# A change to a kernel

A Trainium2 kernel in raw Bass. Each change is traced through the code before it is run; then its result is given, and at the end why.

## The inputs

From the reference program:

~~~python
D_MODEL = 1024
BATCH = 1
SEQ = 512
DEPTH = 1
MEM_LEN = 256
MLA_HEADS = 8
QK_NOPE = 64
QK_ROPE = 32
V_HEAD = 64
Q_LORA = 256
KV_LORA = 256
ROPE_THETA = 10000.0
Q_BLOCK = 128
S5_GROUP_CH = 16
S5_WIDTH = 512
S5_GROUPS = S5_WIDTH // S5_GROUP_CH
S5_STATE = 64
DT_MIN = 1e-3
DT_MAX = 1e-1
XATTN_HEADS = 4
XATTN_HEAD_DIM = 128
N_EXPERTS = 64
TOP_K = 8
N_EXPERT_GROUPS = 8
TOPK_GROUPS = 4
EXPERT_FF = 256
SHARED_FF = 256
ROUTED_SCALE = 2.5
MOE_BLOCK = 128
LN_EPS = 1e-5
RMS_EPS = 1e-6
DEEPNORM_ALPHA = (2.0 * DEPTH) ** 0.25
DEEPNORM_BETA = (8.0 * DEPTH) ** -0.25
IN_SIZES = (Q_LORA, KV_LORA, QK_ROPE, S5_WIDTH, D_MODEL, D_MODEL)
IN_WIDTH = sum(IN_SIZES)
IN_OFFSETS = tuple(int(v) for v in np.cumsum(IN_SIZES)[:-1])
_first_inputs = first_inputs
_narrow_inputs = first_inputs
D_MIX = D_MODEL
D_A = D_MIX // 2
D_B = D_MIX - D_A
HEAD_DIM = 64
H_A = D_A // HEAD_DIM
H_B = D_B // HEAD_DIM
N_KV = 2
GQA = H_B // N_KV
D_KV = N_KV * HEAD_DIM
CHUNK = 128
N_GATES = 3
def setup_inputs(seed=0):
    out = dict(first_inputs(seed))
    for name, value in second_inputs(seed + 1).items():
        if name != "x":
            out[name + "_2"] = value
    return out
def setup_inputs(seed=0):
    import zlib
    import numpy as np
    out = dict(_drawn_inputs(seed))
    spreads = {}
    factors = {}
    for name, (base, spread) in spreads.items():
        noise = np.random.default_rng([zlib.crc32(name.encode()), seed]).standard_normal(out[name].shape)
        drawn = base * np.exp(spread * noise) if base else spread * noise
        out[name] = __import__('jax').numpy.asarray(drawn.astype(out[name].dtype))
    for name, factor in factors.items():
        out[name] = (out[name] * factor).astype(out[name].dtype)
    return out
~~~

## The kernel

This version passes the check below. Parts that the changes do not touch are left out, as marked.

~~~python
from contextlib import ExitStack
import numpy as np
import concourse.bass as bass
from concourse import mybir
F32 = mybir.dt.float32
I32 = mybir.dt.int32
U32 = mybir.dt.uint32
ALU = mybir.AluOpType
ACT = mybir.ActivationFunctionType
AX = mybir.AxisListType.X
P = 128
T = 512
NT = T // P
D = 1024
KD = D // P
NMEM = 256
H1, NOPE, ROPE = 8, 64, 32
# ... lines 18 to 72 left out
class Plan:
    def __init__(self, order, banks):
        self.n, self.read, self.by, self.where, self.before = {}, {}, {}, {}, {}
# ... lines 76 to 101 left out
        return [(w, i) for w, i, _ in self.order[:n - 1] if self.where[w, i] == bank][-1]
    def full(self, name, i):
# ... lines 104 to 111 stand in the diff
    def s5_in(i):
        add("s5r", i, "dve")
        add("s5i", i, "dve")
    def s5_out(i):
        if i % 4 == 3:
            add("s5y", i // 4, "dve")
    for i in range(4):
        add("u", i, "act")
    for t in range(NT):
        add("hqkv", t, "act")
        s5_in(t)
# ... lines 123 to 128 stand in the diff
        add("q", h, "dve")
        if h % 3 == 0:
            s5_in(4 + h // 3)
        if h % 3 == 1:
            s5_out(2 + h // 3)
    for c in range(4):
        add("kn", c, "act")
    s5_in(7)
# ... lines 137 to 163 stand in the diff
        add("mix", i, "dve")
    for h in range(XH):
# ... lines 166 to 258 left out
            add("fd", 2 * DOWN_PARTS.index(p) + t, "act" if p == "p1" else "dve")
    return o
# ... lines 261 to 276 stand in the diff
    p += [("mix", k, ("mix", 7)) for k in range(8)]
    p += [("kx", h, ("kx", h)) for h in range(4)]
# ... lines 279 to 299 left out
def host_stream(w):
# ... lines 301 to 323 left out
    krope = np.concatenate([kr, kr, ks, ks], 1)
    qh = []
    for h in range(H1):
# ... lines 327 to 329 left out
    ukv = w_ukv.reshape(256, H1, 128)
# ... lines 331 to 344 left out
    make = {
        "u": lambda i: a_panel(w_in, 544 + i * P), "hqkv": lambda i: two(w_in, i, 0),
        "krope": lambda i: a_panel(krope, 0), "q": lambda i: pair(qh, i, 4), "kn": lambda i: pair(kn, i, 4),
        "v": lambda i: two(vv, 0, 0), "gm": lambda i: a_panel(w_in, gmla0 + i * P),
        "ym": lambda i: pair(w["w_mla_o"][0], i, 2), "gs": lambda i: a_panel(w_in, gs50 + i * P),
# ... lines 350 to 444 left out
def build(nc, a, out, scratch):
    plan = Plan(psum_order(), 8)
    with ExitStack() as ctx:
# ... lines 448 to 452 left out
        def tile(name, i):
            return bank[plan.where[name, i]]
        slab1, slab2, slab3, slab4 = [sb(f"slab{i}", 4096) for i in range(1, 5)]
        slab6, slab7, slab8, slab9 = [sb(f"slab{i}", 2048) for i in range(6, 10)]
        work = sb("work", 6656)
# ... lines 458 to 474 left out
        def fm(slab, k, at=0):
            return slab[:, at + k * T:at + (k + 1) * T]
# ... lines 477 to 485 left out
        xT = slab1
        qhat, khat = slab2, slab3
        hq = work[:, 0:2048].rearrange("p (t n) -> p t n", t=4)
        hT = work[:, 2048:4096]
        v_tok = slab6[:, :].rearrange("p (t n) -> p t n", t=4)
        oT = slab7
        rope_k, krope, krope_t = slab7[:, 0:512], slab7[:, 512:1024], slab7[:, 1024:1536]
        s5tmp = slab7[:, 1536:2048]
        uT = slab8
        yT = slab9
# ... lines 496 to 507 left out
        def probs(v, qt, w=None):
            w = (qt + 1) * P if w is None else w
            at = (v % 2) * 1280 + pofs[qt]
            return work[:, at:at + w]
        def probsT(v):
# ... lines 513 to 519 stand in the diff
        kxT = slab8[:, 0:1024].rearrange("p (h n) -> p h n", h=4)
        vx = slab8[:, 1024:2048].rearrange("p (t n) -> p t n", t=2)
        x1T, xqT, oxT, x2, x2T = slab1, slab7, slab9, slab4, slab2
# ... lines 523 to 530 left out
        def xprobs(h, qt):
            at = (h % 2) * 1280 + qt * 256
            return work[:, at:at + 256]
        rt_at = [0]
        def rt(n):
# ... lines 536 to 538 left out
            return work[:, at:at + n]
# ... lines 540 to 546 left out
        sd_w = work[:, 4608:6656]
# ... lines 548 to 559 left out
        gsilu = [slab9[0:CAP, 512 * b:512 * b + FF] for b in range(2)]
        hid = [slab9[0:CAP, 512 * b + FF:512 * b + 2 * FF] for b in range(2)]
        hidT = [slab9[:, 1024 + 256 * b:1024 + 256 * b + 2 * CAP] for b in range(2)]
        gu_w = [ring[:, 0:4096], ring[:, 4096:8192], slab1[:, :], slab2[:, :]]
        dn_w = [ring[:, 8192:10240], ring[:, 10240:12288], slab3[:, 0:2048], slab3[:, 2048:4096]]
        SLOT_HOME = {0: "work", 1: "ring_lo", 2: "ring_hi", 3: "slab1", 4: "work", 5: "slab2", 6: "slab1", 7: "ring_lo"}
        homes = {"work": work[:, 0:4096], "ring_lo": ring[:, 0:4096], "ring_hi": ring[:, 4096:8192], "slab1": slab1[:, :], "slab2": slab2[:, :]}
        yslot = {k: [homes[h][:, t * D:(t + 1) * D] for t in range(NT)] for k, h in SLOT_HOME.items()}
        nth_use = {k: sum(SLOT_HOME[j] == h for j in range(k + 1)) for k, h in SLOT_HOME.items()}
        diag = {5: [s5x[:, 2048 + t * P:2048 + (t + 1) * P] for t in range(NT)],
                4: [s5x[:, 2560 + t * P:2560 + (t + 1) * P] for t in range(NT)],
                7: [work[:, 4096 + t * P:4096 + (t + 1) * P] for t in range(NT)]}
# ... lines 572 to 576 left out
        wsT = work[:, 0:1024].rearrange("p (h n) -> p h n", h=8)
# ... lines 578 to 583 left out
        aT = slab9
# ... lines 585 to 590 left out
        bsq = slab9
# ... lines 592 to 596 left out
        def nsa_p(w, j, q, k0=0, k1=None):
            at = (w % 2) * 2560
            return work[:, at + tri_at(j, q, k0):at + tri_at(j, q, q + 1 if k1 is None else k1)]
# ... lines 600 to 608 left out
        tb1, tb2, tb3, tb4 = [blocks(work[:, 1024 * i:1024 * i + 1024]) for i in range(4)]
# ... lines 610 to 612 left out
        def kept(n, i):
            at = 4096 + 1024 * (n % 2) + 256 * i
            return work[:, at:at + 256]
# ... lines 616 to 621 left out
        UNITS = FT
# ... lines 623 to 638 left out
        xb, yb = g_blocks(xT, (0, 2048), 4), g_blocks(yT, (0, 1024), 2)
# ... lines 640 to 696 left out
        tiny = sm(8)
        psum_full = sem("psum_full")
        act_evac = sem("act_evac")
        dve_evac = sem("dve_evac")
# ... lines 701 to 712 left out
        merged_ready = sem("merged_ready")
# ... lines 714 to 739 left out
        sums_ready, t_ready, gate_ready, actf_ready = sem("sums_ready"), sem("t_ready"), sem("gate_ready"), sem("actf_ready")
# ... lines 741 to 757 left out
        def _(sp):
# ... lines 759 to 777 left out
            for j in range(2):
                sp.dma_start(xT[:, 2048 * j:2048 * (j + 1)], a["x_fm"][:, 2048 * j:2048 * (j + 1)]).then_inc(in_x[j], 16)
# ... lines 780 to 868 left out
        def _(pe):
            closed = [0]
            def free(name, i):
                key = plan.before[name, i]
                if key:
                    pe.wait_ge(act_evac if plan.by[key] == "act" else dve_evac, plan.done(*key))
# ... lines 875 to 878 left out
            def evac(name, i):
                pe.wait_ge(act_evac if plan.by[name, i] == "act" else dve_evac, plan.done(name, i))
            def need(what, i):
                n = panel_at[what, i]
                pe.wait_ge(landed[slot(n)], 16 * uses(n))
            def product(name, i, lhs, rhs, dst=None, new=True, last=True):
                if new:
                    free(name, i)
                dst = tile(name, i)[:, :] if dst is None else dst
                for k in range(len(lhs)):
                    mm = nc.tensor.matmul(dst, lhs[k], rhs[k], start=(k == 0), stop=(k == len(lhs) - 1))
                if last:
                    close(mm, name, i)
                return mm
# ... lines 893 to 897 left out
            def mcols(what, i, kn, at=0):
                p = panel(what, i)
                return [p[:, (at + k) * P:(at + k + 1) * P] for k in range(kn)]
            def s5_in(i):
                r = slice(32 * (i % 4), 32 * (i % 4) + 32)
                for name, m in (("s5r", b_re), ("s5i", b_im)):
                    product(name, i, [m[r, i // 4, :]], [fm(uT, i // 4)[r, :]])
            def s5_out(i):
                if i % 4 == 0:
                    free("s5y", i // 4)
                pe.wait_ge(s5_x, i + 1)
                r = slice(32 * (i % 4), 32 * (i % 4) + 32)
                dst = tile("s5y", i // 4)[r, :]
                nc.tensor.matmul(dst, c_re[:, i, :], s5xr[i % 2], start=True, stop=False)
                mm = nc.tensor.matmul(dst, c_im[:, i, :], s5xi[i % 2], start=False, stop=True)
                if i % 4 == 3:
                    close(mm, "s5y", i // 4)
                else:
                    mm.then_inc(s5_used, 1)
            def nsa_scores(w, m):
                i, br, q, j = w // 2, w % 2, m // 2, m % 2
                r = slice(64 * j, 64 * j + 64)
                product("s2", 8 * w + m, [fm(q2T, i)[r, q * P:(q + 1) * P]], [(ksT, kwT)[br][r, 0:(q + 1) * P]],
# ... lines 921 to 948 left out
            for i in range(4):
                need("u", i)
                free("u", i)
                w = mcols("u", i, KD)
                for k in range(KD):
                    if i == 0 and k % 4 == 0:
                        pe.wait_ge(in_x[k // 4], 16)
                    mm = nc.tensor.matmul(tile("u", i)[:, :], w[k], fm(xT, k), start=(k == 0), stop=(k == KD - 1))
                close(mm, "u", i)
            for t in range(NT):
                if t == 0:
                    for k in range(4):
                        need("hqkv", k)
                product("hqkv", t, [fm(xT, k)[:, t * P:(t + 1) * P] for k in range(KD)],
# ... lines 963 to 967 left out
                s5_in(t)
            s5_out(0)
# ... lines 970 to 975 stand in the diff
            for h in range(H1):
                if h == 0:
                    evac("hT", 1)
                if h % 4 == 0:
                    need("q", h // 4)
                product("q", h, mcols("q", h // 4, 2, 2 * (h % 4)), [fm(hT, k) for k in range(2)])
                if h % 3 == 0:
                    s5_in(4 + h // 3)
                if h % 3 == 1:
                    s5_out(2 + h // 3)
            need("kn", 0)
            evac("hT", 3)
            for c in range(4):
                product("kn", c, mcols("kn", 0, 2, 2 * c), [fm(hT, 2 + k) for k in range(2)])
            s5_in(7)
            s5_out(5)
            need("v", 0)
# ... lines 993 to 1002 stand in the diff
                    pe.wait_ge(khat_ready, h // 4 + 1)
                    for qt in range(NT):
# ... lines 1005 to 1010 left out
                if h >= 2:
# ... lines 1012 to 1017 left out
                    for k in range(NT):
# ... lines 1019 to 1043 stand in the diff
                    key = plan.last_before("memT" if n == 0 else "kc", i)
                    pe.wait_ge(act_evac if plan.by[key] == "act" else dve_evac, plan.done(*key))
# ... lines 1046 to 1070 left out
            for n in range(G_UNITS):
                q, kind = n // 3, n % 3
                if kind < 2:
                    for m in (2 * q, 2 * q + 1):
                        need(("gs", "glu")[kind], m)
# ... lines 1076 to 1080 left out
                    g_unit(n, 2, g_weights(n), lambda i: g_sums(n, i), yb, yt, 4)
                if n >= G_UNITS - 4:
# ... lines 1083 to 1089 stand in the diff
                    for k in range(KD):
                        need("mix", k)
                product("mix", i, [fm(merged, k)[:, t * P:(t + 1) * P] for k in range(KD)],
                        [panel("mix", k)[:, half * 512:half * 512 + 512] for k in range(KD)])
            for h in range(XH):
                need("kx", h)
                if h == 0:
                    evac("memT", 3)
                product("kx", h, mcols("kx", h, KD), [memT[:, k * 256:(k + 1) * 256] for k in range(KD)],
                        tile("kx", h)[:, 0:256])
            for t in range(2):
                if t == 0:
                    for k in range(4):
                        need("vx", k)
                product("vx", t, [memT[:, k * 256 + t * P:k * 256 + (t + 1) * P] for k in range(KD)],
# ... lines 1105 to 1108 left out
            for h in range(XH):
                need("xq", h)
# ... lines 1111 to 1113 left out
                product("xq", h, mcols("xq", h, KD), [fm(x1T, k) for k in range(KD)])
            for h in range(XH + 2):
                if h < XH:
                    evac("xq", h)
                    evac("kx", h)
                    for qt in range(NT):
                        product("xs", 4 * h + qt, [fm(xqT, h)[:, qt * P:(qt + 1) * P]], [kxT[:, h, :]],
                                tile("xs", 4 * h + qt)[:, 0:256])
                if h >= 2:
# ... lines 1123 to 1126 left out
                    product("xo", g, [vx[:, k, g * P:(g + 1) * P] for k in range(2)],
# ... lines 1128 to 1134 left out
            for i in range(8):
                t, half = i // 2, i % 2
                if i == 0:
                    for k in range(4):
                        need("xa", k)
                product("xa", i, [fm(oxT, k)[:, t * P:(t + 1) * P] for k in range(4)],
# ... lines 1141 to 1177 left out
            for c in range(2):
                for name in ("sg", "su"):
                    need(name, c)
                    free(name, c)
                    w = mcols(name, c, KD)
# ... lines 1183 to 1316 left out
            for i in range(8):
                t, half = i // 2, i % 2
                if i == 0:
                    for k in range(KD):
                        need("uv", k)
                if half == 0:
                    evac("hT2", 2 * t + 1)
                product("uv", i, [fm(h2T, k)[:, t * P:(t + 1) * P] for k in range(KD)],
# ... lines 1325 to 1327 left out
            for z, c in ((0, None), (None, 0), (1, None), (2, None), (None, 1)):
                if z is None:
                    need("kc", c)
                    product("kc", c, mcols("kc", c, KD), [fm(h2T, k) for k in range(KD)])
# ... lines 1332 to 1337 left out
            for t in range(NT):
                if t == 0:
                    for k in range(4):
                        need("vs", k)
                product("vs", t, [fm(h2T, k)[:, t * P:(t + 1) * P] for k in range(KD)],
# ... lines 1343 to 1345 left out
            for h in range(8):
                product("sv", h, [wsT[:, h, :]], [vg[:, :, 64 * h:64 * h + 64]],
                        tile("sv", h)[:, 0:256].rearrange("p (c d) -> p c d", c=4))
            evac("kc", 1)
            for what, name, x, j0 in (("w1k", "ck", kcA, 0), ("w1v", "ck", vcA, 2)):
                for k in range(4):
                    need(what, k)
# ... lines 1353 to 1386 left out
            for k in range(4):
                need("woa", k)
            evac("aT", 3)
            for i in range(8):
                t, half = i // 2, i % 2
                product("woa", i, [fm(aT, k)[:, t * P:(t + 1) * P] for k in range(4)],
                        [panel("woa", k)[:, half * 512:half * 512 + 512] for k in range(4)])
            for qt in range(NT):
# ... lines 1395 to 1401 stand in the diff
                nsa_scores(0, m)
            for w in range(NW + 2):
# ... lines 1404 to 1438 left out
            for i in range(8):
                t, half = i // 2, i % 2
                if i == 0:
                    for k in range(4):
                        need("wob", k)
                product("wob", i, [fm(bT, k)[:, t * P:(t + 1) * P] for k in range(4)],
# ... lines 1445 to 1485 left out
            for n in range(2):
                name = ("fg", "fu")[n]
                need(name, 0)
                need(name, 1)
# ... lines 1490 to 1505 left out
            for n in range(2, UNITS):
                name, j = ("fg", "fu")[n % 2], n // 2
                need(name, 2 * j)
                need(name, 2 * j + 1)
# ... lines 1510 to 1519 left out
            def plain_steps(k):
                need("fd", 2 * k)
# ... lines 1522 to 1550 left out
            for k in range(KH):
                for t in range(2):
                    down_step("p5", t, k, s1_at(k)[:, t * P:(t + 1) * P], t1_at(k))
                if k % 2 == 0:
                    need("fb", k // 2)
# ... lines 1556 to 1563 left out
        def _(act):
            def full(name, i):
                act.wait_ge(psum_full, plan.full(name, i))
            def copy(name, i, dst, src, scale=1.0):
                full(name, i)
                nc.scalar.activation(dst, src, ACT.Copy, scale=scale).then_inc(act_evac, 1)
# ... lines 1570 to 1575 left out
            def s5_tables(i):
                act.wait_ge(s5_frac, i + 1)
                if i >= 2:
                    act.wait_ge(s5_x, i - 1)
                c, s = s5cos[i % 2], s5sin[i % 2]
                nc.scalar.activation(c, s5f, ACT.Abs).then_inc(act_step, 1)
                astep[0] += 1
                nc.scalar.activation(s, s5f, ACT.Sin, scale=SIN_SCALE)
                act.wait_ge(act_step, astep[0])
                nc.scalar.activation(c, c, ACT.Sin, scale=-SIN_SCALE, bias=half_pi).then_inc(s5_tab, 1)
                if i + 1 < NST:
                    s5_rounds(i + 1)
            astep = [0]
            def exp(name, n, m, dst, width, freed):
# ... lines 1590 to 1592 left out
                nc.scalar.activation(dst, tile(name, n)[:, 0:width], ACT.Exp, bias=nmax[:, m % 4:m % 4 + 1],
                                     accum_out=rsum[:, m % 4:m % 4 + 1]).then_inc(act_evac, 1)
# ... lines 1595 to 1614 left out
            s5_tables(0)
            for i in range(4):
                copy("u", i, fm(uT, i), tile("u", i)[:, :])
            for t in range(NT):
                copy("hqkv", t, hq[:, t, :], tile("hqkv", t)[:, :])
                act.wait_ge(act_evac, plan.done("hqkv", t))
                for b in range(2):
                    nc.scalar.activation(fm(hT, 2 * (t % 2) + b)[:, 0:256], hq[:, t, 256 * b:256 * b + 256], ACT.Square,
                                         accum_out=sumsq[:, 2 * t + b:2 * t + b + 1]).then_inc(sumsq_ready, 1)
# ... lines 1624 to 1629 stand in the diff
            for i in range(4, 7):
                s5_tables(i)
            act.wait_ge(krope_ready, 1)
            for i in range(2):
                dst = khat[64:128, 4 * i * T:4 * (i + 1) * T].rearrange("p (h n) -> p h n", h=4)
                nc.scalar.activation(dst, krope[64:128, :].unsqueeze(1).broadcast_to([64, 4, T]), ACT.Copy).then_inc(khat_ready, 1)
            for c in range(4):
                full("kn", c)
                nc.scalar.activation(fm(khat, 2 * c)[0:64, :], tile("kn", c)[0:64, :], ACT.Copy)
                nc.scalar.activation(fm(khat, 2 * c + 1)[0:64, :], tile("kn", c)[64:128, :], ACT.Copy).then_inc(act_evac, 1)
# ... lines 1640 to 1650 stand in the diff
                            ("pt", 4 * (h - 2) + qt) if h >= 2 else None)
                if h >= 2:
# ... lines 1653 to 1658 stand in the diff
                        full("pt", 4 * g + qt)
                        if g >= 2:
                            full("o", g - 2)
                        nc.scalar.activation(probsT(g)[:, 0:qt + 1, qt * P:(qt + 1) * P],
                                             tile("pt", 4 * g + qt)[:, 0:(qt + 1) * P].rearrange("p (k n) -> p k n", n=P),
                                             ACT.Copy).then_inc(act_evac, 1)
# ... lines 1665 to 1682 stand in the diff
            for t in range(2):
                act.dma_start(memtok[t], a["mem"][t * P:(t + 1) * P, :]).then_inc(in_mem, 16)
# ... lines 1685 to 1688 left out
            for n in range(G_UNITS):
# ... lines 1690 to 1693 left out
                if n % 3 < 2:
                    act.wait_ge(unit_read, 7 * n + 7)
                    x = g_out(n)
                    nc.scalar.activation(x, x, ACT.Sigmoid).then_inc(gate_ready, 1)
                if n >= G_UNITS - 4:
# ... lines 1699 to 1704 left out
                    i.then_inc(act_evac, 1)
            for h in range(XH):
                copy("kx", h, kxT[:, h, :], tile("kx", h)[:, 0:256])
            for t in range(2):
                copy("vx", t, vx[:, t, :], tile("vx", t)[:, :])
            for c in range(1, KD, 2):
                copy("x1T", c, fm(x1T, c), tile("x1T", c)[:, :])
# ... lines 1712 to 1714 left out
            for h in range(XH):
                copy("xq", h, fm(xqT, h), tile("xq", h)[:, :], XD ** -0.5)
            for h in range(XH + 2):
# ... lines 1718 to 1721 left out
                if h >= 2:
                    copy("xo", h - 2, fm(oxT, h - 2), tile("xo", h - 2)[:, :])
                if 1 <= h <= XH:
                    g = h - 1
                    for qt in (1, 3):
# ... lines 1727 to 1729 left out
                        nc.scalar.activation(probsT(g)[:, 0:2, qt * P:(qt + 1) * P],
                                             tile("xpt", 4 * g + qt)[:, 0:256].rearrange("p (k n) -> p k n", n=P),
                                             ACT.Copy).then_inc(act_evac, 1)
            for c in range(1, KD, 2):
                full("x2T", c)
                nc.scalar.activation(fm(x2T, c), tile("x2T", c)[:, :], ACT.Identity, scale=col("ln2_g", c),
                                     bias=col("ln2_b", c)).then_inc(act_evac, 1)
            act.wait_ge(lg_parts, 1)
            copy("lgT", 0, lgT, tile("lgT", 0)[:, :])
            full("lg", 0)
            nc.scalar.activation(score, tile("lg", 0)[:, 0:256], ACT.Sigmoid).then_inc(act_evac, 1)
# ... lines 1741 to 1743 left out
            for c in range(2):
                full("sg", c)
                nc.scalar.activation(shsig[c], tile("sg", c)[:, :], ACT.Silu).then_inc(act_evac, 1)
# ... lines 1747 to 1835 left out
            def tile_turned(t):
                for h in range(2):
# ... lines 1838 to 1842 left out
                    i.then_inc(act_evac, 1)
            def uv_out(i):
                full("uv", i)
                nc.scalar.activation((ug, vg)[i % 2][:, i // 2, :], tile("uv", i)[:, :], ACT.Gelu_apprx_tanh).then_inc(act_evac, 1)
# ... lines 1847 to 1864 left out
            act.wait_ge(act_evac, plan.done("uv", 7))
# ... lines 1866 to 1868 left out
            for z in range(Z_UNITS):
# ... lines 1870 to 1874 left out
                if z < 2:
                    act.wait_ge(unit_read, 7 * n + 7)
                    nc.scalar.activation(z_out[z], z_out[z], ACT.Copy, scale=64 ** -0.5).then_inc(gate_ready, 1)
            for t in range(NT):
                full("vs", t)
                nc.scalar.activation(vsw[:, t, :], tile("vs", t)[:, 0:256], ACT.Copy)
                nc.scalar.activation(gates[:, t, :], tile("vs", t)[:, 256:280], ACT.Copy).then_inc(act_evac, 1)
            act.wait_ge(cmp_ready, 1)
            nc.scalar.activation(gates, gates, ACT.Sigmoid).then_inc(act_ready, 1)
            for c in range(4):
                full("ck", c)
                dst = (h1k, h1v)[c // 2][:, c % 2, :].rearrange("p (j n) -> p j n", j=2)[:, :, 0:NC_]
                nc.scalar.activation(dst, tile("ck", c)[:, 0:62].rearrange("p (j n) -> p j n", j=2),
                                     ACT.Gelu_apprx_tanh).then_inc(act_evac, 1)
            act.wait_ge(dve_evac, plan.done("sv", 7))
# ... lines 1890 to 1895 left out
            i.then_inc(act_evac, 1)
# ... lines 1897 to 1903 left out
            def nsa_exp(w, m):
                q, j = m // 2, m % 2
                at = 8 * (w % 2) + m
                act.wait_ge(dve_evac, plan.done("s2", 8 * w + m))
# ... lines 1908 to 1910 left out
            def nsa_turned(w, m):
# ... lines 1912 to 1917 left out
                nc.scalar.activation(nsa_pT(w, 512 * m, 512 * m + 512), tile("pt2", 5 * w + m)[:, :], ACT.Copy).then_inc(act_evac, 1)
            for w in range(NW + 2):
# ... lines 1920 to 1932 left out
                if w >= 2 and w % 2 == 1:
# ... lines 1934 to 1936 left out
                    nc.scalar.activation(fm(bT, i), tile("o2", i)[:, :], ACT.Copy, scale=col("out_b", i)).then_inc(act_evac, 1)
                if 1 <= w <= NW:
                    nsa_turned(w - 1, 4)
            def half_turned(i):
# ... lines 1941 to 1945 left out
                ins.then_inc(act_evac, 1)
# ... lines 1947 to 1953 left out
            for n in range(1, UNITS):
# ... lines 1955 to 1958 left out
                if n % 2 == 1:
                    act.wait_ge(unit_read, 7 * (F0 + n) if n > 1 else 7 * F0 + 13)
                    x = unit_out(n - 1)
                    nc.scalar.activation(x, x, ACT.Silu).then_inc(gate_ready, 1)
# ... lines 1963 to 1965 left out
        def _(dve):
# ... lines 1967 to 1974 left out
            def full(name, i):
                dve.wait_ge(psum_full, plan.full(name, i))
            def ts(out_, in_, s1, s2, op0, op1=ALU.bypass):
                return nc.vector.tensor_scalar(out_, in_, s1, s2, op0, op1)
            def tt(out_, x, y, op):
                return nc.vector.tensor_tensor(out_, x, y, op)
            def stt(out_, x, s, y, op0, op1):
                return nc.vector.scalar_tensor_tensor(out_, x, s, y, op0, op1)
            def copy(name, i, dst, src):
                full(name, i)
                nc.vector.tensor_copy(dst, src).then_inc(dve_evac, 1)
# ... lines 1986 to 2003 left out
            for b, dst in ((0, rope_q[:, :]), (1, rope_k)):
                link(ts(krope, rope_k, col("freq", b), None, ALU.mult))
                link(ts(tiny[:, 0:1], col("phase", b), 0.25, None, ALU.mult))
                link(ts(krope_t, krope, 1.0 / (2 * np.pi), tiny[:, 0:1], ALU.mult, ALU.add))
                link(ts(krope_t, krope_t, MAGIC, None, ALU.add))
                link(ts(krope_t, krope_t, MAGIC, None, ALU.subtract))
                link(stt(krope, krope_t, -TWO_PI_HI, krope, ALU.mult, ALU.add))
                link(stt(krope, krope_t, -TWO_PI_LO, krope, ALU.mult, ALU.add))
                link(ts(tiny[:, 1:2], col("phase", b), np.pi / 2, None, ALU.mult))
                link(ts(krope, krope, tiny[:, 1:2], PI_LIM, ALU.add, ALU.min))
                ts(dst, krope, -PI_LIM, None, ALU.max).then_inc(rope_arg, 1)
# ... lines 2015 to 2020 left out
            def s5_core(i):
                dve.wait_ge(s5_tab, 2 * i + 2)
                c, s = s5cos[i % 2], s5sin[i % 2]
                zr, zi = s5zr[i % 2], s5zi[i % 2]
                if i >= 1:
                    dve.wait_ge(s5_z, i)
                if i >= 2:
                    dve.wait_ge(s5_x, i - 1)
                full("s5r", i)
                tt(s5wr, tile("s5r", i)[:, :], c, ALU.mult)
                tt(zr, tile("s5r", i)[:, :], s, ALU.mult).then_inc(dve_evac, 1)
                full("s5i", i)
                tt(s5wi, tile("s5i", i)[:, :], c, ALU.mult)
                tt(zi, tile("s5i", i)[:, :], s, ALU.mult).then_inc(dve_evac, 1)
                if i + 1 < NST:
                    s5_turns(i + 1)
                dve.wait_ge(dve_evac, plan.done("s5i", i))
                tt(s5wr, s5wr, zi, ALU.add)
                link(tt(s5wi, s5wi, zr, ALU.subtract))
                m = mag[:, i:i + 1].broadcast_to([P, T])
                nc.vector.tensor_tensor_scan(zr, m, s5wr, 0.0, ALU.mult, ALU.add)
                nc.vector.tensor_tensor_scan(zi, m, s5wi, 0.0, ALU.mult, ALU.add).then_inc(s5_z, 1)
            def s5_y(j):
                full("s5y", j)
                stt(fm(yT, j), fm(uT, j), col("s5_d", j), tile("s5y", j)[:, :], ALU.mult, ALU.add).then_inc(dve_evac, 1)
                dve.wait_ge(dve_evac, plan.done("s5y", j))
                nc.vector.tensor_copy(tiny[:, 2:3], tiny[:, 0:1]).then_inc(y_ready, 1)
# ... lines 2048 to 2107 left out
            for i in range(3):
                s5_core(i)
            dve.wait_ge(sumsq_ready, 8)
            dve.wait_ge(act_evac, plan.done("hqkv", 3))
# ... lines 2112 to 2116 left out
            s5_core(3)
            dve.wait_ge(rope_tab, 2)
            full("krope", 0)
            tt(krope[64:128, :], tile("krope", 0)[0:64, :], rope_k[0:64, :], ALU.mult)
            tt(krope_t[64:128, :], tile("krope", 0)[64:128, :], rope_k[64:128, :], ALU.mult).then_inc(dve_evac, 1)
            dve.wait_ge(dve_evac, plan.done("krope", 0))
            tt(krope[64:128, :], krope[64:128, :], krope_t[64:128, :], ALU.add).then_inc(krope_ready, 1)
            for h in range(H1):
                full("q", h)
                tt(fm(qhat, h), tile("q", h)[:, :], rope_q[:, :], ALU.mult).then_inc(dve_evac, 1)
                if h % 3 == 0:
                    s5_core(4 + h // 3)
# ... lines 2129 to 2135 stand in the diff
                                        negate=True).then_inc(max_ready, 1)
            def softmax_scale(name, i, p, gates_=None):
                dve.wait_ge(act_evac, plan.done(name, i + 3))
# ... lines 2139 to 2151 left out
                                      tile(name, i)[:, 0:width].rearrange("p (k n) -> p k n", n=P)).then_inc(dve_evac, 1)
            for h in range(H1 + 2):
# ... lines 2154 to 2179 stand in the diff
                    dve.wait_ge(unit_part, 7 * n + PART[p] + 1)
                    if part:
                        dve.wait_ge(unit_read, 7 * n + part)
                    tt(dst, bank_of(p), y, ALU.add).then_inc(unit_read, 1)
# ... lines 2184 to 2215 left out
            full("ym", KD - 1)
# ... lines 2217 to 2219 left out
            for n in range(G_UNITS):
                q, kind = n // 3, n % 3
# ... lines 2222 to 2234 stand in the diff
                    x = merged[:, 1024 * q:1024 * q + 1024]
                    tt(x, x, v, ALU.add).then_inc(merged_ready, 2)
# ... lines 2237 to 2242 left out
            def residual(name, dst, res):
                for t in range(NT):
# ... lines 2245 to 2249 left out
                    dve.wait_ge(dve_evac, plan.done(name, 2 * t + 1))
# ... lines 2251 to 2258 left out
            for c in range(0, KD, 2):
                copy("x1T", c, fm(x1T, c), tile("x1T", c)[:, :])
# ... lines 2261 to 2271 left out
            def xa_half(t, half):
# ... lines 2273 to 2276 left out
                dve.wait_ge(dve_evac, plan.done("xa", i))
# ... lines 2278 to 2297 left out
            dve.wait_ge(act_evac, plan.done("lg", 0))
# ... lines 2299 to 2346 left out
            def shared_hidden(c):
                full("su", c)
                dve.wait_ge(act_evac, plan.done("sg", c))
# ... lines 2350 to 2352 left out
            n, done = pick(0, score), []
            for k in range(TOPK):
                if k >= 2:
                    dve.wait_ge(dve_step, done[k - 2])
# ... lines 2357 to 2360 left out
            dve.wait_ge(dve_step, done[-1])
# ... lines 2362 to 2367 left out
            dve.wait_ge(dve_evac, plan.done("pos", 0))
# ... lines 2369 to 2470 left out
            def slots_added(t):
# ... lines 2472 to 2476 left out
                dve.wait_ge(dve_evac, plan.done("sd", 2 * t + 1))
# ... lines 2478 to 2526 left out
            dve.wait_ge(act_evac, plan.done("hT2", 7))
# ... lines 2528 to 2544 left out
            dve.wait_ge(act_evac, plan.done("vs", 3))
# ... lines 2546 to 2553 left out
            for qt in range(NT):
# ... lines 2555 to 2558 left out
                dve.wait_ge(dve_evac, plan.done("sc", qt))
# ... lines 2560 to 2636 left out
            dve.wait_ge(dve_evac, plan.done("sb", 0))
# ... lines 2638 to 2652 left out
            for t in range(NT):
# ... lines 2654 to 2658 left out
                dve.wait_ge(dve_evac, plan.done("wob", 2 * t + 1))
# ... lines 2660 to 2671 left out
            dve.wait_ge(act_evac, plan.done("h4T", 7))
            dve.wait_ge(dve_evac, plan.done("h4T", 6))
# ... lines 2674 to 2676 left out
                def add(n, dst, p, y, part=None):
                    dve.wait_ge(unit_part, 7 * F0 + unit_at(n, p) + 1)
                    if part:
                        dve.wait_ge(unit_read, 7 * F0 + read_at(n, part) + 1)
                    tt(dst, unit_bank(n, p), y, ALU.add).then_inc(unit_read, 1)
# ... lines 2682 to 2696 left out
            for n in range(UNITS):
# ... lines 2698 to 2700 left out
                    dve.wait_ge(actf_ready, j - 1)
                if n >= 2:
# ... lines 2703 to 2709 stand in the diff
            dve.wait_ge(unit_part, 7 * (F0 + UNITS))
            dve.wait_ge(unit_read, 7 * (F0 + UNITS))
            dve.wait_ge(actf_ready, KH)
            def down_sums(k):
# ... lines 2714 to 2721 left out
                done = 4 * (F0 + UNITS) + 8 * k
                tt(s1_at(k), a21, a22, ALU.add).then_inc(sums_ready, 1)
                tt(t1_at(k), w12, w11, ALU.subtract).then_inc(sums_ready, 1)
                dve.wait_ge(sums_ready, done + 1)
                tt(s2_at(k), s1_at(k), a11, ALU.subtract).then_inc(sums_ready, 1)
                dve.wait_ge(sums_ready, done + 2)
# ... lines 2728 to 2730 left out
                dve.wait_ge(sums_ready, done + 3)
                tt(s4_at(k), a12, s2_at(k), ALU.subtract).then_inc(sums_ready, 1)
                dve.wait_ge(sums_ready, done + 4)
# ... lines 2734 to 2742 left out
            def read(p, t):
                dve.wait_ge(dve_evac, plan.done("fd", 2 * DOWN_PARTS.index(p) + t))
            for t in range(2):
# ... lines 2746 to 2748 left out
                dve.wait_ge(act_evac, plan.done("fd", t))
# ... lines 2750 to 2785 left out
        def _(pool):
# ... lines 2787 to 2800 left out
            nc.gpsimd.memset(tiny, 0.0)
# ... lines 2802 to 2886 left out
            with pool.If(n_ov > 0):
                pool.wait_ge(xtr_full, NE)
                nc.gpsimd.tensor_copy(tiny[:, 4:5], minus_half[:, 0:1]).then_inc(ov["idx"], 1)
# ... lines 2890 to 2986 left out
~~~

## The check

Each version is built for the chip and then run in the instruction-level simulator with its race detector on. The run must end, and the outputs must be finite and agree with the reference within bounds. A version can fail by a data race, a semaphore race, a deadlock, NaN or inf, wrong values, a read of memory that it has not written, or a refusal by the build. The simulator fills memory that was never written with NaN and refuses most reads of bytes that still belong to an earlier tile.

## Change 1, to the kernel above

~~~diff
--- before.py
+++ after.py
@@ -104,8 +104,8 @@
         return self.n[name, i]
     def done(self, name, i):
         return self.read[name, i]
-ATT_IN = {2: 9, 5: 10}
-ATT_OUT = {0: 6, 1: 7, 2: 8, 5: 9, 8: 10}
+GM_FIRST, GM_LAST = 6, 7
+S5_AT = {**{h: 8 + h for h in range(6)}, 8: 14, 9: 15}
 def psum_order():
     o = []
     add = lambda name, i, by: o.append((name, i, by))
@@ -123,6 +123,7 @@
     s5_out(0)
     add("krope", 0, "dve")
     s5_out(1)
+    add("gm", GM_FIRST, "act")
     for c in range(4):
         add("hT", c, "act")
     for h in range(H1):
@@ -137,27 +138,29 @@
     s5_out(5)
     for t in range(NT):
         add("v", t, "act")
-    s5_in(8)
     for h in range(H1 + 2):
-        if h in ATT_OUT:
-            s5_out(ATT_OUT[h])
         if h < H1:
             for qt in range(NT):
                 add("s", 4 * h + qt, "act")
         if h >= 2:
             add("o", h - 2, "act")
-        if h in ATT_IN:
-            s5_in(ATT_IN[h])
+        if h < GM_FIRST:
+            add("gm", h, "act")
+        if h < H1:
+            s5_out(6 + h)
+        if h in S5_AT:
+            s5_in(S5_AT[h])
         if 1 <= h <= H1:
             for qt in range(NT):
                 add("pt", 4 * (h - 1) + qt, "act" if qt % 2 else "dve")
     for m in range(KD):
-        add("gm", m, "act")
-        if m < 5:
-            s5_in(11 + m)
+        if m == 6:
+            add("gm", GM_LAST, "act")
+        if m == 7:
+            s5_out(15)
         add("ym", m, "dve")
-        if 2 <= m < 7:
-            s5_out(9 + m)
+        if m == 4:
+            s5_out(14)
     for c in range(4):
         add("memT", c, "act")
     for i in range(8):
@@ -261,16 +264,16 @@
 G_UNITS = 3 * KD // 2
 Z_UNITS = 3
 F0 = G_UNITS + Z_UNITS
+SIGS = GM_FIRST + 1
 def panel_plan():
     p = [("u", i, ("u", i)) for i in range(4)]
     p += [("hqkv", i, ("hqkv", 3)) for i in range(4)]
-    p += [("krope", 0, ("krope", 0))]
+    p += [("krope", 0, ("krope", 0)), ("gm", GM_FIRST, ("gm", GM_FIRST))]
     p += [("q", i, ("q", 4 * i + 3)) for i in range(2)]
     p += [("kn", 0, ("kn", 3)), ("v", 0, ("v", 3))]
-    for m in range(KD):
-        p += [("gm", m, ("gm", m))]
-        if m % 2 == 0:
-            p += [("ym", m // 2, ("ym", m + 1))]
+    p += [("gm", m, ("gm", m)) for m in range(GM_FIRST)]
+    p += [("ym", i, ("ym", 2 * i + 1)) for i in range(3)]
+    p += [("gm", GM_LAST, ("gm", GM_LAST)), ("ym", 3, ("ym", 7))]
     for q in range(KD // 2):
         p += [("gs", m, ("unit", 3 * q)) for m in (2 * q, 2 * q + 1)]
         p += [("glu", m, ("unit", 3 * q + 2)) for m in (2 * q, 2 * q + 1)]
@@ -513,7 +516,7 @@
             at = 2560 + (v % 2) * 2048
             return work[:, at:at + 2048].rearrange("p (k n) -> p k n", k=4)
         merged = slab2
-        sig_a = [fm(work, 0), fm(work, 1)]
+        gm_home = {m: fm(slab9, 3) if m == GM_FIRST else fm(merged, m) for m in range(KD)}
         xtok, x1 = slab3, slab4
         memtok = [work[:, 3072:4096], work[:, 4096:5120]]
         memT = slab6
@@ -970,6 +973,10 @@
             need("krope", 0)
             product("krope", 0, mcols("krope", 0, KD), [fm(xT, k) for k in range(KD)])
             s5_out(1)
+            def gm(m):
+                need("gm", m)
+                product("gm", m, mcols("gm", m, KD), [fm(xT, k) for k in range(KD)])
+            gm(GM_FIRST)
             for c in range(4):
                 pe.wait_ge(norm_ready, NORM["hq"] + 4)
                 turn("hT", c, [hq[:, t, c * P:(c + 1) * P] for t in range(NT)])
@@ -993,10 +1000,7 @@
             for t in range(NT):
                 product("v", t, [fm(hT, 2 + k)[:, t * P:(t + 1) * P] for k in range(2)],
                         [panel("v", 0)[:, k * 512:(k + 1) * 512] for k in range(2)])
-            s5_in(8)
             for h in range(H1 + 2):
-                if h in ATT_OUT:
-                    s5_out(ATT_OUT[h])
                 if h < H1:
                     evac("q", h)
                     evac("kn", h // 2)
@@ -1019,25 +1023,29 @@
                         mm = nc.tensor.matmul(tile("o", g)[r, k * P:T], v_tok[:, k, 64 * g:64 * g + 64],
                                               probsT(g)[:, k, k * P:T], start=(k == 0), stop=(k == NT - 1))
                     close(mm, "o", g)
-                if h in ATT_IN:
-                    s5_in(ATT_IN[h])
+                if h < GM_FIRST:
+                    gm(h)
+                if h < H1:
+                    s5_out(6 + h)
+                if h in S5_AT:
+                    s5_in(S5_AT[h])
                 if 1 <= h <= H1:
                     g = h - 1
                     for qt in range(NT):
                         pe.wait_ge(probs_ready, 4 * g + qt + 1)
                         turn("pt", 4 * g + qt, [probs(g, qt)[:, k * P:(k + 1) * P] for k in range(qt + 1)])
             for m in range(KD):
-                need("gm", m)
-                product("gm", m, mcols("gm", m, KD), [fm(xT, k) for k in range(KD)])
-                if m < 5:
-                    s5_in(11 + m)
+                if m == 6:
+                    gm(GM_LAST)
+                if m == 7:
+                    s5_out(15)
                 if m % 2 == 0:
                     need("ym", m // 2)
                 if m == 0:
                     evac("o", 7)
                 product("ym", m, mcols("ym", m // 2, 4, 4 * (m % 2)), [fm(oT, k) for k in range(4)])
-                if 2 <= m < 7:
-                    s5_out(9 + m)
+                if m == 4:
+                    s5_out(14)
             def g_product(n, p, w, x, kn):
                 i = PART[p]
                 if n in (0, G_UNITS):
@@ -1083,7 +1091,7 @@
                     c = n - (G_UNITS - 4)
                     pe.wait_ge(norm_ready, NORM["mem"] + 2)
                     turn("memT", c, [memtok[t][:, (2 * c + j) * P:(2 * c + j + 1) * P] for j in range(2) for t in range(2)])
-            pe.wait_ge(merged_ready, 2 * KD)
+            pe.wait_ge(merged_ready, KD)
             for i in range(8):
                 t, half = i // 2, i % 2
                 if i == 0:
@@ -1395,7 +1403,7 @@
                 pe.wait_ge(cmp_exp, NT + qt + 1)
                 turn("pct", qt, [scs[:, qt, 4 * j:4 * j + 4, :].rearrange("p h n -> p (h n)") for j in range(2)])
             evac("vs", 3)
-            pe.wait_ge(gate_ready, KD + 2)
+            pe.wait_ge(gate_ready, SIGS + KD + 2)
             evac("vcc", 0)
             evac("pct", 3)
             for m in range(4):
@@ -1624,6 +1632,7 @@
                     act.wait_ge(sumsq_ready, 2 * t + b + 1)
                 if t < 3:
                     s5_tables(t + 1)
+            copy("gm", GM_FIRST, gm_home[GM_FIRST], tile("gm", GM_FIRST)[:, :])
             for c in range(4):
                 g = col("q_norm_g", c) if c < 2 else col("kv_norm_g", c - 2)
                 copy("hT", c, fm(hT, c), tile("hT", c)[:, :], g)
@@ -1640,11 +1649,10 @@
             s5_tables(7)
             for t in range(NT):
                 copy("v", t, v_tok[:, t, :], tile("v", t)[:, :])
-            s5_tables(8)
             act.dma_start(scratch["y"][0:CAP * PITCH, :], a["zeros"].broadcast_to([CAP * PITCH, D])).then_inc(y_pad, 16)
             for h in range(H1 + 2):
-                if h in ATT_IN:
-                    s5_tables(ATT_IN[h])
+                if h in S5_AT and h < H1:
+                    s5_tables(S5_AT[h])
                 if h < H1:
                     for qt in range(NT):
                         exp("s", 4 * h + qt, 4 * h + qt, probs(h, qt), (qt + 1) * P,
@@ -1653,6 +1661,10 @@
                     g = h - 2
                     r = slice(64 * (g % 2), 64 * (g % 2) + 64)
                     copy("o", g, fm(oT, g // 2)[r, :], tile("o", g)[r, :])
+                if h < GM_FIRST:
+                    copy("gm", h, gm_home[h], tile("gm", h)[:, :])
+                if h == H1:
+                    s5_tables(S5_AT[h])
                 if 1 <= h <= H1:
                     g = h - 1
                     for qt in (1, 3):
@@ -1665,18 +1677,14 @@
             def gelu(j):
                 act.wait_ge(y_ready, j + 1)
                 nc.scalar.activation(fm(yT, j), fm(yT, j), ACT.Gelu_apprx_tanh).then_inc(gelu_ready, 1)
-            gelu(0)
-            gelu(1)
-            for m in range(KD):
-                if m < 5:
-                    s5_tables(11 + m)
-                if m == 5:
-                    gelu(2)
-                full("gm", m)
-                if m >= 2:
-                    act.wait_ge(merged_ready, m - 1)
-                nc.scalar.activation(sig_a[m % 2], tile("gm", m)[:, :], ACT.Sigmoid).then_inc(act_evac, 1)
-            gelu(3)
+            act.wait_ge(act_evac, plan.done("gm", GM_FIRST - 1))
+            for m in range(GM_FIRST + 1):
+                nc.scalar.activation(fm(merged, m), gm_home[m], ACT.Sigmoid).then_inc(gate_ready, 1)
+            s5_tables(15)
+            full("gm", GM_LAST)
+            nc.scalar.activation(gm_home[GM_LAST], tile("gm", GM_LAST)[:, :], ACT.Sigmoid).then_inc(act_evac, 1)
+            for j in range(NT):
+                gelu(j)
             act.dma_start(gb[:, 0:D], a["rows"][0:1, :].broadcast_to([P, D])).then_inc(in_ln, 16)
             act.dma_start(gb[:, D:2 * D], a["rows"][1:2, :].broadcast_to([P, D])).then_inc(in_ln, 16)
             act.dma_start(xtok[:, :], a["x_tm"]).then_inc(in_xtok, 16)
@@ -2129,7 +2137,6 @@
                 if h == 4:
                     s5_y(0)
             s5_core(7)
-            s5_core(8)
             def softmax_max(name, i, m, width):
                 full(name, i)
                 nc.vector.tensor_reduce(nmax[:, m % 4:m % 4 + 1], tile(name, i)[:, 0:width], AX, ALU.max,
@@ -2154,26 +2161,28 @@
                 if h < H1:
                     for qt in range(NT):
                         softmax_max("s", 4 * h + qt, 4 * h + qt, (qt + 1) * P)
-                if h == 1:
-                    s5_y(1)
-                if h in ATT_IN:
-                    s5_core(ATT_IN[h])
+                if h in S5_AT and h < H1:
+                    s5_core(S5_AT[h])
                 if 1 <= h <= H1:
                     g = h - 1
                     for qt in (0, 2):
                         turned("pt", 4 * g + qt, g, qt, (qt + 1) * P, "o" if g >= 2 else None, g - 2)
                 if h < H1:
                     softmax_scale("s", 4 * h, lambda qt: probs(h, qt))
+                if h in (1, 5):
+                    s5_y(1 + h // 4)
             for m in range(KD):
-                if m < 5:
-                    s5_core(11 + m)
+                if m < 2:
+                    s5_core(14 + m)
+                if m == 7:
+                    s5_y(3)
                 full("ym", m)
-                dve.wait_ge(act_evac, plan.done("gm", m))
-                tt(fm(merged, m), tile("ym", m)[:, :], sig_a[m % 2], ALU.mult).then_inc(dve_evac, 1)
-                dve.wait_ge(dve_evac, plan.done("ym", m))
-                nc.vector.tensor_copy(tiny[:, 3:4], tiny[:, 0:1]).then_inc(merged_ready, 1)
-                if m % 4 == 2:
-                    s5_y(2 + m // 4)
+                if m == GM_LAST:
+                    dve.wait_ge(act_evac, plan.done("gm", m))
+                else:
+                    dve.wait_ge(gate_ready, m + 1)
+                tt(fm(merged, m), tile("ym", m)[:, :], fm(merged, m), ALU.mult).then_inc(dve_evac, 1)
+            dve.wait_ge(dve_evac, plan.done("ym", KD - 1))
             def add_parts(n, x, kept_at, bank_of):
                 p1, u2, u3, u4 = [kept_at(i) for i in range(4)]
                 def add(dst, p, y, part=None):
@@ -2222,13 +2231,13 @@
                 if kind == 0:
                     dve.wait_ge(act_evac, plan.done("gm", KD - 1))
                     if q > 0:
-                        dve.wait_ge(merged_ready, KD + 2 * q)
+                        dve.wait_ge(merged_ready, 2 * q)
                 add_parts(n, g_out(n), lambda i: g_kept(n, i), lambda p: bank[PART[p]][:, 0:256])
                 if n + 2 < G_UNITS:
                     g_weight_sums(n + 2)
                 if kind == 2:
                     a, b, v = g_out(n - 2), g_out(n - 1), g_out(n)
-                    dve.wait_ge(gate_ready, 2 * q + 2)
+                    dve.wait_ge(gate_ready, SIGS + 2 * q + 2)
                     link(tt(a, a, b, ALU.mult))
                     dve.wait_ge(unit_read, 7 * n + 7)
                     link(tt(v, v, a, ALU.mult))
@@ -2703,7 +2712,7 @@
                     add_parts(F0 + n, x, lambda i: kept(n, i), lambda p: unit_bank(n, p))
                 if n % 2 == 1:
                     dve.wait_ge(unit_read, 7 * (F0 + n) + 7)
-                    dve.wait_ge(gate_ready, KD + 2 + j + 1)
+                    dve.wait_ge(gate_ready, SIGS + KD + 2 + j + 1)
                     tt(x, x, unit_out(n - 1), ALU.mult).then_inc(actf_ready, 1)
                 if 0 < n < UNITS - 2:
                     weight_sums(n + 2)
~~~

### Trace

1. The hunks in order.
   - Constants: ATT_IN and ATT_OUT go; GM_FIRST=6, GM_LAST=7 and S5_AT={0:8, 1:9, 2:10, 3:11, 4:12, 5:13, 8:14, 9:15} come.
   - psum_order: gm6 moves before hT, gm0..5 into the attention loop, gm7 to m==6. s5_in and s5_out are re-spread.
   - panel_plan: the gm and ym panels are reordered. SIGS=7.
   - sig_a (work) gives way to gm_home: slots of merged (slab2), with gm6 in slab9 slot 3.
   - PE: the same moves; merged_ready target 16→8; gate_ready target +7.
   - ACT: copies of gm, moved tables, seven sigmoids that increment gate_ready, then gm7 and the gelus.
   - DVE: s5_core and s5_y moved; the merge waits on gate_ready; the per-m merged_ready increment is gone.
   - G units and FF units: new thresholds.

2. Storage of the gm copies. `gm_home[h]` for h<6 is slab2 slot h, which is also `fm(qhat, h)`. Does the copy overwrite a q still being read? On PE, "s" of head h precedes `gm(h)`, and the copy waits for gm's psum_full. The Trainium skill says that matmuls complete in program order on the tensor engine, so a closed gm h means that head h's scores are read. Slot 7 is written after `full("gm", GM_LAST)`, and slot 6 after ACT's exp of head 7. Both come after their q reads.

3. slab9 slot 3 holds gm6 until the sigmoid for m=6 reads it. `s5_y(3)` writes that slot at m==7. Before it, DVE at m=6 executed `dve.wait_ge(gate_ready, m + 1)`, which is 7, the increment of exactly that sigmoid. The slot is released in time. Whether an early user of slab9 sits in unprinted lines cannot be read here.

4. merged_ready. The old total was 8 per-m increments plus 4·2 = 16. The new total is 4·2 = 8, and PE waits for KD = 8. The DVE wait `2 * q` equals what q earlier groups add. The removed `merged_ready` wait on ACT protected sig_a, which no longer exists. The ym products are completed by `dve.wait_ge(dve_evac, plan.done("ym", KD - 1))` before merged is added to.

5. gate_ready. The MLA sigmoids add 7; the G units add 2 for each q, 8 in all; the Z units add 2. The targets `SIGS + 2 * q + 2`, `SIGS + KD + 2` and `SIGS + KD + 2 + j + 1` agree with this.

6. PE order against plan order. In the attention loop PE issues s, o, gm, s5_out, s5_in, pt, as psum_order does. In the m loop both have gm7 at 6, s5_out(15) before ym7, and s5_out(14) after ym4. gm6 stands after s5_out(1) in both. psum_full counts therefore agree.

7. ACT order against plan order. ACT evacuates s, o, gm, then odd pt in each h; gm6 precedes hT; gm7 is last. The plan's "act" entries stand in that order.

8. DVE order against plan order. `done` returns `self.read[name, i]`, one number compared with one counter, `dve_evac`. The body that fills `read` is left out; the only inputs visible are the order list and the number of banks. `dve_evac` is incremented by DVE in its own program order, so the two orders must agree.

   h=0: the plan has s5r8, s5i8; DVE runs `s5_core(8)`. These agree.

   h=1: the plan calls `s5_out(6 + h)` = s5_out(7), and 7 % 4 == 3 adds ("s5y", 1, "dve"). Then s5_in(9) adds s5r9 and s5i9, then pt0 and pt2. With c increments before, the plan numbers are s5y1 = c+1, s5r9 = c+2, s5i9 = c+3, pt0 = c+4, pt2 = c+5.

   DVE at h=1 runs softmax_max, then `s5_core(S5_AT[h])` = s5_core(9), then the turned pt, then softmax_scale, and only at the end `if h in (1, 5): s5_y(1 + h // 4)`. The actual numbers are s5r9 = c+1, s5i9 = c+2, pt0 = c+3, pt2 = c+4, s5y1 = c+5.

9. Does the disagreement matter inside s5_core(9)? It has `tt(zi, ...s).then_inc(dve_evac, 1)`, then `s5_turns(10)`, then `dve.wait_ge(dve_evac, plan.done("s5i", i))`. The target is c+3. The counter stands at c+2, and the next increment, pt0, comes from DVE itself after this wait. No other printed engine increments dve_evac. DVE waits for its own later instruction.

10. Could the counter have been ahead, so that c+3 is reached? Before h=1 the plan's dve entries are those of the q loop (s5y0 directly after q4), s5_in(7) and s5_in(8). DVE runs q4, s5_y(0), s5_core(7), s5_core(8): equal totals, no surplus. In the old code s5_y(1) came before pt at h=1 and no s5_core stood there, so the orders agreed.

11. Could an unprinted rule in Plan reorder the reads? The diff changes DVE's order and prints no DVE-side list for it. A fixed rule by name that put s5y or s5_in after pt would have contradicted the old layout, where s5y1 and s5_in(10) preceded pt on DVE. Nothing printed rescues the count.

12. Remaining places, briefly. h=5 repeats the same inversion with s5y2 and s5_core(13). At h=8 the plan numbers s5_14 before pt28 and pt30, while DVE does `s5_core(14 + m)` after them; s5_15 stands before ym0 in the plan and after it on DVE. There the target for s5i15 would be met one increment early, by s5r15, so the read of zi would be unordered. That is a race behind the first stop. Table order on ACT (14 at h==8, 15 after the loop) is consistent with the cores.

13. Weighing. The slot reuse and the new semaphore totals hold up. The moved s5_y(1) makes DVE wait at h=1, in s5_core(9), for a dve_evac value that needs an increment DVE issues later. This holds on every schedule and precedes the possible race with cores 14 and 15. PE, ACT and Pool then starve behind DVE. The forecast is a deadlock, with the unprinted body of Plan as the only reservation.

Verdict before the run: it deadlocks (chance of passing: 7 in 100).

### Result

The version deadlocked.

~~~text
DeadlockException: Deadlock detected!
simulate(): machine quiescent with 33 timeline(s) still parked — deadlock:
  core 0 I-100: parked on SemWait { wait: SyncWait { sync_type: semaphore, id: 100, ant_name: Some("psum_full"), wait_mode: sem_ge_imm, wait_value: Some(72), wait_reg: None }, receive_overhead_ns: 0 }
  core 0 I-10673: parked on SemWait { wait: SyncWait { sync_type: semaphore, id: 135, ant_name: Some("s5_z"), wait_mode: sem_ge_imm, wait_value: Some(10), wait_reg: None }, receive_overhead_ns: 8 }
  core 0 I-5894: parked on SemWait { wait: SyncWait { sync_type: semaphore, id: 143, ant_name: Some("max_ready"), wait_mode: sem_ge_imm, wait_value: Some(9), wait_reg: None }, receive_overhead_ns: 4 }
  core 0 I-7457: parked on SemWait { wait: SyncWait { sync_type: semaphore, id: 102, ant_name: Some("dve_evac"), wait_mode: sem_ge_imm, wait_value: Some(31), wait_reg: None }, receive_overhead_ns: 7 }
[cut]
~~~

## Trying a fix

Steps 8 and 9 found it: dve_evac 31 is plan.done("s5i", 9), while DVE stops at 30. max_ready 9 and s5_z 10 belong to work starved behind it. Step 12's misplaced cores 14 and 15 are mended too; the message is cut.

~~~diff
--- before.py
+++ after.py
@@ -2162,5 +2162,7 @@
                     for qt in range(NT):
                         softmax_max("s", 4 * h + qt, 4 * h + qt, (qt + 1) * P)
-                if h in S5_AT and h < H1:
+                if h in (1, 5):
+                    s5_y(1 + h // 4)
+                if h in S5_AT:
                     s5_core(S5_AT[h])
                 if 1 <= h <= H1:
@@ -2170,9 +2172,5 @@
                 if h < H1:
                     softmax_scale("s", 4 * h, lambda qt: probs(h, qt))
-                if h in (1, 5):
-                    s5_y(1 + h // 4)
             for m in range(KD):
-                if m < 2:
-                    s5_core(14 + m)
                 if m == 7:
                     s5_y(3)
~~~

DVE now follows psum_order: s5y1 and s5y2 precede cores 9 and 13, core 14 precedes pt28, and core 15 precedes ym0. PE already closes each s5y before the next s5r, so the earlier read adds no circular wait. Tables 14 and 15 need nothing later from DVE. The open risk is left-out code: an early user of slab9 slot 3, or a left-out threshold. Passing is more likely than not. Chance of passing: 77 in 100.

The patched version passed the check.

The pass confirms that the wait is reachable once DVE follows `psum_order`; the patched version was not run on a chip. The patch cures the fault. It gives up running `softmax_scale` before `s5_y(1)` and `s5_y(2)`, and placing cores 14 and 15 among the ym merges. Moving `s5_out(6 + h)` behind pt in plan and PE alike would be another place for the first repair. No run tested either hunk alone.

## Why change 1 failed

DVE has to raise `dve_evac` in the order of `psum_order`, because `plan.done` turns each entry into one value of that counter. The code that fills those values is left out; that they follow the order list is inferred, and the awaited 31 agrees with it. Before the change, `s5_y(1)` stood ahead of the pt reads at h=1, and no core stood there. A chip would hang too: the Trainium skill lists unsatisfiable semaphore waits among the causes of kernel hangs.

The trace in hindsight. Steps 8 to 10 decided it; with c = 28 their c+3 is the awaited value. Step 10's list of earlier entries leaves out s5_in(0) to s5_in(3) and krope, nine reads that the 28 includes. Step 8 rested on the left-out body of `Plan`; the printed value settles that doubt and the reservations of steps 11 and 13.

Step 12's second fault was never reached. Besides s5i15, the target of s5i14 would have been met early, by pt30. The patched version reads core 14 before pt28 and core 15 before ym0, as planned, so both targets again count the increments that they name. Whether the old order would have raised a race is not shown: links in the left-out `s5_turns` might have ordered core 14.

To carry over. When PSUM reads are moved in a kernel whose wait values come from one planned order, list each engine's evacuations in program order beside the plan and compare the counter at every self-wait. If a read that the plan puts before a self-waiting read is issued only after the wait, and no read that the plan puts later has been issued in its place, the engine waits for its own later instruction; if the self-waiting read itself is issued later than planned, as with core 14, its target is met too early.
